# A change to a kernel

A Trainium2 kernel in raw Bass. Each change is traced through the code before it is run; then its result is given, and at the end why.

## The inputs

From the reference program:

~~~python
D_MODEL = 1024
BATCH = 1
SEQ = 512
DEPTH = 1
LRU_WIDTH = 512
LRU_BLOCKS = 8
LRU_BLOCK_DIM = LRU_WIDTH // LRU_BLOCKS
LRU_CONV = 4
LRU_C = 8.0
N_HEADS = 8
HEAD_DIM = 64
ATT_WIDTH = N_HEADS * HEAD_DIM
MIX_WIDTH = LRU_WIDTH + ATT_WIDTH
IN_WIDTH = 2 * LRU_WIDTH + 3 * ATT_WIDTH
MOBA_BLOCK = 256
MOBA_TOPK = 3
Q_CHUNK = 32
D_FF = 3072
FFN_CONV = 3
PLE_DIM = 256
EPS = 1e-6
NEG = -1e30
kernel_name = "hymba_rglru_moba_convffn_ple"
_drawn_inputs = setup_inputs
def setup_inputs(seed: int = 0) -> dict:
    key = jax.random.key(seed)
    ks = jax.random.split(key, 24)
    f32 = jnp.float32
    def nrm(k, shape, scale):
        return jax.random.normal(k, shape, f32) * scale
    def gain(k, shape):
        return 1.0 + 0.05 * jax.random.normal(k, shape, f32)
    u = jax.random.uniform(ks[9], (DEPTH, LRU_WIDTH), f32, 0.9, 0.999)
    a0 = u ** (1.0 / LRU_C)
    lru_lambda = jnp.log(a0) - jnp.log1p(-a0)
    return {
        "x": nrm(ks[0], (BATCH, SEQ, D_MODEL), 1.0),
        "p": nrm(ks[1], (DEPTH, BATCH, SEQ, PLE_DIM), 1.0),
        "ln_mix": gain(ks[2], (DEPTH, D_MODEL)),
        "w_in": nrm(ks[3], (DEPTH, D_MODEL, IN_WIDTH), D_MODEL ** -0.5),
        "conv_w": nrm(ks[4], (DEPTH, LRU_CONV, LRU_WIDTH), LRU_CONV ** -0.5),
        "conv_b": nrm(ks[5], (DEPTH, LRU_WIDTH), 0.01),
        "gate_a_w": nrm(ks[6], (DEPTH, LRU_BLOCKS, LRU_BLOCK_DIM, LRU_BLOCK_DIM), LRU_BLOCK_DIM ** -0.5),
        "gate_a_b": nrm(ks[7], (DEPTH, LRU_WIDTH), 0.01),
        "gate_x_w": nrm(ks[8], (DEPTH, LRU_BLOCKS, LRU_BLOCK_DIM, LRU_BLOCK_DIM), LRU_BLOCK_DIM ** -0.5),
        "gate_x_b": nrm(ks[10], (DEPTH, LRU_WIDTH), 0.01),
        "lru_lambda": lru_lambda,
        "q_gain": gain(ks[11], (DEPTH, HEAD_DIM)),
        "k_gain": gain(ks[12], (DEPTH, HEAD_DIM)),
        "w_out": nrm(ks[13], (DEPTH, MIX_WIDTH, D_MODEL), MIX_WIDTH ** -0.5),
        "ln_ffn": gain(ks[14], (DEPTH, D_MODEL)),
        "w_up": nrm(ks[15], (DEPTH, D_MODEL, 2 * D_FF), D_MODEL ** -0.5),
        "ffn_conv_w": nrm(ks[16], (DEPTH, FFN_CONV, D_FF), FFN_CONV ** -0.5),
        "ffn_conv_b": nrm(ks[17], (DEPTH, D_FF), 0.01),
        "w_down": nrm(ks[18], (DEPTH, D_FF, D_MODEL), D_FF ** -0.5),
        "ln_ple": gain(ks[19], (DEPTH, D_MODEL)),
        "w_ple_gate": nrm(ks[20], (DEPTH, D_MODEL, D_MODEL), D_MODEL ** -0.5),
        "w_ple_proj": nrm(ks[21], (DEPTH, PLE_DIM, D_MODEL), PLE_DIM ** -0.5),
    }
def setup_inputs(seed=0):
    import zlib
    import numpy as np
    out = dict(_drawn_inputs(seed))
    spreads = {}
    factors = {'gate_a_b': 64.0,
     'gate_x_b': 60.922,
     'q_gain': 6.474,
     'k_gain': 7.162,
     'ffn_conv_b': 8.0,
     'ln_ple': 7.356,
     'conv_b': 2.798}
    for name, (base, spread) in spreads.items():
        noise = np.random.default_rng([zlib.crc32(name.encode()), seed]).standard_normal(out[name].shape)
        drawn = base * np.exp(spread * noise) if base else spread * noise
        out[name] = __import__('jax').numpy.asarray(drawn.astype(out[name].dtype))
    for name, factor in factors.items():
        out[name] = (out[name] * factor).astype(out[name].dtype)
    return out
~~~

## The kernel

This version passes the check below. Parts that the changes do not touch are left out, as marked.

~~~python
from contextlib import ExitStack
import concourse.bass as bass
from concourse import mybir
F32 = mybir.dt.float32
F32R = mybir.dt.float32r
I32 = mybir.dt.int32
ALU = mybir.AluOpType
ACT = mybir.ActivationFunctionType
AX = mybir.AxisListType
P = 128
T = 512
TT = T // P
D = 1024
KD = D // P
LRU = 512
LT = LRU // P
HEADS = 8
DH = 64
PAIRS = HEADS // 2
FF = 3072
FT = FF // P
# ... lines 22 to 24 left out
RING = 4
CW = 1024
KB = 1024
C_XL = 0
C_GL = C_XL + LT
C_Q = C_GL + LT
C_K = C_Q + 4
C_V = C_K + 4
# ... lines 33 to 40 stand in the diff
V_LN_MIX, V_CONV_W, V_CONV_B, V_BA, V_BX, V_LAM = 0, 8, 24, 28, 32, 40
V_LN_FFN, V_LN_PLE, V_QG, V_KG, NA = 44, 52, 60, 61, 62
V_FCW, V_FCB, NB = NA, NA + 3 * FT, 4 * FT
NV = NA + NB
# ... lines 45 to 53 left out
    for half, tiles in enumerate(halves):
# ... lines 55 to 60 left out
STEPS = 2 * PAIRS
V_ORDER = (0, 1, 2, 3)
TURNED = [(0, 0, 512, (0,)), (512, 1, 512, (1, 3)), (1024, 2, 256, (2,))]
PV_BANK = 7
TEND = 0
FILL_BANK = [2, 3, 7, 3, 3, 3, 3, 3]
OA_BANK = [3, 4, 5, 6, 0, 1, 2, 7]
# ... lines 68 to 73 stand in the diff
    with ExitStack() as ctx:
        arena = 203 * KB
        base = [nc.sbuf_base + 31 & ~31]
        def at(name, shape, offset, dt=F32):
            return nc.alloc_sbuf_tensor_at(name, shape, dt, offset=base[0] + offset)
        def sem(name):
            return ctx.enter_context(nc.semaphore(name))
        raw = [at(f"raw{s}", [P, CW], 4 * KB * s) for s in range(RING)]
        whi = [at(f"whi{s}", [P, CW], 4 * KB * (4 + s), F32R) for s in range(RING)]
        wlo = [at(f"wlo{s}", [P, CW], 4 * KB * (8 + s), F32R) for s in range(RING)]
        res = at("res", [P, KD, T], 48 * KB)
        uhi = at("uhi", [P, KD, T], 64 * KB, F32R)
        ulo = at("ulo", [P, KD, T], 80 * KB, F32R)
        BIG = 96 * KB
# ... lines 88 to 100 left out
        qT = [at("qThi", [P, PAIRS, T], BIG + 76 * KB, F32R), at("qTlo", [P, PAIRS, T], 207 * KB, F32R)]
        kT = [at(f"kT{p}", [P, 2, T], off * KB, F32R) for p, off in enumerate((180, 184, 96, 100))]
        k_more = [None] + [at(f"k_more{p}", [P, 2, T], off * KB, F32R) for p, off in ((1, 188), (2, 215), (3, 192))]
        q_spare = [None, k_more[1][:, 0, :], k_more[1][:, 1, :], k_more[2][:, 0, :]]
        gw = at("gw", [P, LT, P], BIG + 92 * KB)
        gwlo = at("gwlo", [P, LT, P], BIG + 92 * KB, F32R)
# ... lines 107 to 119 stand in the diff
        acc = at("acc", [P, T], 202 * KB)
        C0 = 204 * KB
        ident = at("ident", [P, P], C0)
        ones = at("ones", [P, P], C0 + 512)
        ones_r = at("ones_r", [P, P], C0 + 2560, F32R)
        vec = at("vec", [P, NV], C0 + 1024)
# ... lines 126 to 130 left out
        diag_hi, diag_lo = at("diag_hi", [P, T], TMP + 6 * KB, F32R), at("diag_lo", [P, T], TMP + 4 * KB, F32R)
        acc_hi, acc_lo = at("acc_hi", [P, T], TMP, F32R), at("acc_lo", [P, T], TMP + 2 * KB, F32R)
        rstd_hi = at("rstd_hi", [P, TT], C0 + 1728, F32R)
        lead = at("lead", [P, KD + 2 * P], TMP + 6 * KB)
# ... lines 135 to 142 stand in the diff
        lam4 = vec[:, V_LAM:V_LAM + LT]
        spe4 = at("spe4", [P, LT], C0 + 2304)
        hb12 = at("hb12", [P, 3 * LT], C0 + 2336)
        assert C0 + 2560 + 512 <= 207 * KB and base[0] + 219 * KB <= nc.sbuf_usable_end
        def parts(st):
# ... lines 148 to 154 stand in the diff
        w_hi, w_lo = sem("w_hi"), sem("w_lo")
        chunk_done = sem("chunk_done")
        x_in = [sem(f"x_in{j}") for j in range(TT)]
        vec_in, gw_in, p_in = sem("vec_in"), sem("gw_in"), sem("p_in")
        half_in = [sem(f"half_in{k}") for k in range(KD + 1)]
        half_hi, half_lo, xl_done = sem("half_hi"), sem("half_lo"), sem("xl_done")
        wg_ok = sem("wg_ok")
        ident_ok, dist_ok, pool_step = sem("ident_ok"), sem("dist_ok"), sem("pool_step")
        sp_step, sp_ok = sem("sp_step"), sem("sp_ok")
        exp_lam, exp_ok_lru, row_sq = sem("exp_lam"), sem("exp_ok_lru"), sem("row_sq")
        u_hi, u_lo = sem("u_hi"), sem("u_lo")
# ... lines 166 to 172 left out
        den_ok, lru_step, y_ok, y_hi, y_lo = (sem(n) for n in ("den_ok", "lru_step", "y_ok", "y_hi", "y_lo"))
# ... lines 174 to 179 left out
        low_ok = sem("low_ok")
        v_rows, s_mid, v_hi, v_lo, qg_ok = sem("v_rows"), sem("s_mid"), sem("v_hi"), sem("v_lo"), sem("qg_ok")
        s_done, logit_ok, exp_ok, rinv_ok, prob_ok, top_ok = (
            sem(n) for n in ("s_done", "logit_ok", "exp_ok", "rinv_ok", "prob_ok", "top_ok"))
        pt_done, prT_hi, prT_lo, pv_done = (sem(n) for n in ("pt_done", "prT_hi", "prT_lo", "pv_done"))
        pv_moved, att_ok, att_hi, att_lo = (sem(n) for n in ("pv_moved", "att_ok", "att_hi", "att_lo"))
        half_done = sem("half_done")
# ... lines 187 to 194 stand in the diff
        block = ctx.enter_context(nc.Block())
        @block.sync
        def _(sp):
# ... lines 198 to 203 stand in the diff
            def load_slab(k):
                sp.dma_start(res[:, k, :], x_t[:, k, :]).then_inc(slab_in[k], 16)
            def load_x(j):
                sp.dma_start(xtok[:, j, :], x[j * P:(j + 1) * P, :]).then_inc(x_in[j], 16)
            def load_half(k):
                half_cols = slice((k % 2) * LRU, (k % 2 + 1) * LRU)
                sp.dma_start(raw[k // 2][:, half_cols], weights[(k // 2) * P:(k // 2 + 1) * P, half_cols]).then_inc(half_in[k], 16)
# ... lines 211 to 257 left out
            def key_twice(p):
                sp.wait_ge(k_out[p - 1], 32)
                sp.dma_start(kT[p][lower, :, :].bitcast(F32), kT[p][upper, :, :].bitcast(F32)).then_inc(k_two[p - 1], 16)
# ... lines 261 to 263 left out
            load(C_OA + 1, (C_OA + 1) % RING)
            key_out(3)
            key_twice(2)
# ... lines 267 to 279 stand in the diff
            sp.wait_ge(fin_ok, KD)
            sp.dma_start(out[:, KD - 1, T // 2:T], fin[:, KD - 1, T // 2:T]).then_inc(out_done, 16)
            sp.wait_ge(out_done, 16 * (KD + 1))
        @block.gpsimd
        def _(pool):
# ... lines 285 to 290 left out
            pool.wait_ge(pool_step, 2)
            nc.gpsimd.tensor_copy(dist[:, :], iota[:, :]).then_inc(pool_step, 1)
            pool.wait_ge(pool_step, 3)
# ... lines 294 to 300 stand in the diff
            for n in range(KD + 1):
                k = max(n - 1, 0)
                w = slice(n * 2 * P if n else P, (n + 1) * 2 * P) if n < 2 else slice((k % 2) * LRU, (k % 2 + 1) * LRU)
                pool.wait_ge(half_hi, n + 1)
                nc.gpsimd.tensor_tensor(wlo[k // 2][:, w], raw[k // 2][:, w] if n else lead[:, KD + P:KD + 2 * P],
                                        whi[k // 2][:, w].bitcast(F32), ALU.subtract).then_inc(half_lo, 1)
# ... lines 307 to 328 left out
            pool.wait_ge(prob_ok, 10)
            both_parts(C_OA + 2, 2)
            att_split(1)
# ... lines 332 to 341 stand in the diff
            nc.gpsimd.tensor_tensor(fin[:, KD - 1, left], sg[:, KD - 1, left], res[:, KD - 1, left], ALU.add).then_inc(left_out, 1)
        @block.scalar
        def _(act):
            act.dma_start(lead[:, :], lead_in[:, :]).then_inc(half_in[0], 16)
            def hi_part(c, s, use_done=True):
                act.wait_ge(raw_in[s], (c - s) * (16 // RING) if not isinstance(c, int) else 16 * (c // RING))
                if use_done:
                    act.wait_ge(chunk_done, c - (RING - 1))
                nc.scalar.activation(whi[s][:, :], raw[s][:, :], ACT.Copy).then_inc(w_hi, 1)
# ... lines 351 to 355 left out
            def norm_x(c):
                act.wait_ge(slab_in[c], 16)
                nc.scalar.activation(uhi[:, c, :], res[:, c, :], ACT.Copy,
                                     scale=lead[:, c:c + 1]).then_inc(u_hi, 1)
# ... lines 360 to 382 left out
            for j in range(TT):
                nc.scalar.activation(diag_hi[:, j * P:(j + 1) * P], ident[:, :], ACT.Copy,
                                     scale=rstd_hi[:, j:j + 1].bitcast(F32)).then_inc(diag_ok, 1)
# ... lines 386 to 389 left out
            def tap(m):
                act.wait_ge(xs_ok, m + 1)
                nc.scalar.activation(bank[m][:, :], lq[:, m, :], ACT.Identity,
                                     bias=vec[:, V_CONV_B + m:V_CONV_B + m + 1],
                                     scale=vec[:, V_CONV_W + 3 * LT + m:V_CONV_W + 3 * LT + m + 1]).then_inc(tap_ok, 1)
# ... lines 395 to 492 left out
            for n, j in enumerate(V_ORDER):
# ... lines 494 to 497 left out
                nc.scalar.activation(vs[:, j, :, 0:DH], bank[j][:, :].rearrange("p (h d) -> p h d", d=DH), ACT.Copy,
                                     scale=rstd1[:, j:j + 1]).then_inc(v_hi, 1)
# ... lines 500 to 531 left out
            def norm_hi(m):
                act.wait_ge(res_add, m + 1)
                nc.scalar.activation(uhi[:, m, :], res[:, m, :], ACT.Copy,
                                     scale=vec[:, m + V_LN_FFN:m + V_LN_FFN + 1]).then_inc(u_hi, 1)
# ... lines 536 to 547 left out
                square(m)
            hi_part(C_UP + RING, 0)
            hi_part(C_UP + RING + 1, 1)
# ... lines 551 to 590 stand in the diff
                else:
                    act.wait_ge(chunk_done, C_PP + 1)
                nc.scalar.activation(pp[:, t, :], mbank[t][:, :], ACT.Copy).then_inc(pp_ok, 1)
# ... lines 594 to 610 left out
        def _(dve):
# ... lines 612 to 861 left out
            def split_sum(n):
                dve.wait_ge(acc_ok, n * KD)
                V.tensor_copy(acc_hi[:, :], acc[:, :]).then_inc(acc_split, 1)
                dve.wait_ge(acc_split, 2 * n - 1)
                V.tensor_tensor(acc_lo[:, :], acc[:, :], acc_hi[:, :].bitcast(F32), ALU.subtract).then_inc(acc_split, 1)
            split_sum(1)
            dve.wait_ge(sos_done, 1)
            V.tensor_scalar(rbc[:, :], mbank[7][:, :], 1.0 / D, EPS, ALU.mult, ALU.add).then_inc(ms_ok, 1)
# ... lines 870 to 918 stand in the diff
            dve.wait_ge(std_ok, 3)
            V.reciprocal(rbc[:, :], rbc[:, :]).then_inc(rbc_ok, 1)
            dve.wait_ge(rbc_ok, 3)
            def scale_gate(m, c):
                V.tensor_tensor(sg[:, m, c], mbank[m][:, c], rbc[:, c], ALU.mult).then_inc(gate_ok, 1)
# ... lines 924 to 944 left out
            V.tensor_tensor(sg[:, KD - 1, halves[0]], sg[:, KD - 1, halves[0]], mbank[3][:, 0:T // 2], ALU.mult).then_inc(mul_ok, 1)
            dve.wait_ge(last_done, 2)
            finish(KD, KD - 1, halves[1], mbank[4][:, 0:T // 2])
        @block.tensor
        def _(pe):
            mm = nc.tensor.matmul
            def three(o, ahi, alo, bhi, blo, start, stop):
                mm(o, ahi, bhi, start=start, stop=False)
# ... lines 953 to 959 stand in the diff
                    w = slice((w0 + k) * P, (w0 + k + 1) * P)
                    last = three(o, whi[s][:, w], wlo[s][:, w], vhi[:, k0 + k, :], vlo[:, k0 + k, :],
                                 start and k == 0, stop and k == n_k - 1)
                if done:
                    last.then_inc(chunk_done, 1)
            def tokens(c, s, o, vhi, vlo, k0, start, stop, rows=None, between=None):
                pe.wait_ge(w_lo, c - (RING - 1))
                for j in range(TT):
                    for k in range(2):
                        t, w = slice(j * P, (j + 1) * P), slice(k * T, (k + 1) * T)
                        last = three(o[j][:, :], vhi[:, k0 + k, t], vlo[:, k0 + k, t], whi[s][:, w], wlo[s][:, w],
# ... lines 971 to 977 left out
            def x_lru(k):
                s = k // 2
                w = [slice((k % 2) * LRU + m * P, (k % 2) * LRU + (m + 1) * P) for m in range(LT)]
                first = 0
                if k == 0:
# ... lines 983 to 985 left out
                    first = 1
# ... lines 987 to 996 left out
                for m in range(first, LT):
                    if k == 0 and m == 2:
                        pe.wait_ge(half_lo, 2)
                    last = mm(bank[m][:, :], wlo[s][:, w[m]], uhi[:, k, :], start=False, stop=False)
                if k % 2:
                    last.then_inc(chunk_done, 1)
            def x_lru_last(m):
                for k in (KD - 2, KD - 1):
# ... lines 1005 to 1008 left out
                    last = three(bank[m][:, :], whi[3][:, w], wlo[3][:, w], uhi[:, k, :], ulo[:, k, :], False, k == KD - 1)
# ... lines 1010 to 1143 left out
            def out_att(s, tiles):
                pe.wait_ge(w_lo, C_OA + s - (RING - 1))
                for k, half in sorted(((k, half) for k in tiles for half in range(2)), key=lambda o: (o[0] // 2, o[1])):
# ... lines 1147 to 1151 left out
                    last = three(bank[OA_BANK[2 * s + half]][:, :], whi[s][:, w], wlo[s][:, w],
# ... lines 1153 to 1192 left out
            def channel_sum(k):
                if k == 4:
                    pe.wait_ge(acc_split, 2)
                    mm(mbank[7][:, :], ones_r[:, :], acc_hi[:, :], start=True, stop=False)
                    mm(mbank[7][:, :], ones_r[:, :], acc_lo[:, :], start=False, stop=True).then_inc(sos_done, 1)
            for s in range(2, 4):
                channels(C_UP + s, s, mbank[s][:, :], uhi, ulo, 0, KD, True, True,
                         before=channel_sum if s == 3 else None)
            for s in range(4):
# ... lines 1202 to 1230 stand in the diff
            def gate_first(k):
                pe.wait_ge(u_lo, 2 * KD + k + 1)
            def channel_sum_3(k):
                if k == 0:
                    pe.wait_ge(acc_split, 4)
                    mm(mbank[7][:, :], ones_r[:, :], acc_hi[:, :], start=True, stop=False)
                    mm(mbank[7][:, :], ones_r[:, :], acc_lo[:, :], start=False, stop=True).then_inc(sos_done, 1)
# ... lines 1238 to 1246 stand in the diff
            pe.wait_ge(ms_ok, 3)
            channels(C_PG + KD - 1, (C_PG + KD - 1) % RING, mbank[KD - 1][:, :], uhi, ulo, 0, KD, True, True)
            for half in range(2):
                pe.wait_ge(gate_ok, TT + half)
                project(C_PQ % RING, TT - 1, mbank[TT - 1 + half][:, 0:T // 2],
                        slice(half * (T // 2), (half + 1) * (T // 2))).then_inc(last_done, 1)
def kernel(**inputs):
# ... lines 1254 to 1258 left out
    def chunk(w, r0, nk, c0, width):
        return w[r0:r0 + nk * P, c0:c0 + width].reshape(nk, P, width).transpose(1, 0, 2).reshape(P, nk * width)
    def columns(v):
        return v.reshape(-1, P).T
    w_in, w_out, w_up, w_down, w_pp, w_pg = (a[n] for n in ("w_in", "w_out", "w_up", "w_down", "w_ple_proj", "w_ple_gate"))
    chunks = [chunk(w_in, 2 * s * P, 2, 0, LRU) for s in range(LT)]
# ... lines 1265 to 1272 stand in the diff
    vectors = [columns(a["ln_mix"]), columns(a["conv_w"]), columns(a["conv_b"]), columns(a["gate_a_b"]), np.concatenate([a["gate_x_b"].reshape(2 * LT, DH).T] * 2),
               columns(a["lru_lambda"]), columns(a["ln_ffn"]), columns(a["ln_ple"]),
               np.concatenate([a["q_gain"]] * 2)[:, None], np.concatenate([a["k_gain"]] * 2)[:, None],
               columns(a["ffn_conv_w"]), columns(a["ffn_conv_b"])]
    gates = np.zeros((P, LT, P), np.float32)
    for b in range(2 * LT):
        e, m = b % 2, b // 2
        pair = (a["gate_a_w"][b], a["gate_x_w"][b])
# ... lines 1281 to 1285 left out
    for name, v in packed.items():
        v = np.ascontiguousarray(v)
        arrays[f"in_{name}"] = v
        args.append(nc.dram_tensor(f"in_{name}", list(v.shape), mybir.dt.from_np(v.dtype), kind="ExternalInput").ap())
# ... lines 1290 to 1293 left out
~~~

## The check

Each version is built for the chip and then run in the instruction-level simulator with its race detector on. The run must end, and the outputs must be finite and agree with the reference within bounds. A version can fail by a data race, a semaphore race, a deadlock, NaN or inf, wrong values, a read of memory that it has not written, or a refusal by the build. The simulator fills memory that was never written with NaN and refuses most reads of bytes that still belong to an earlier tile.

## Change 1, to the kernel above

~~~diff
--- before.py
+++ after.py
@@ -33,8 +33,10 @@
 C_OL = C_V + 4
 C_OA = C_OL + 4
 C_UP = C_OA + 4
-C_DN = C_UP + 2 * FT
-C_PP = C_DN + 3 * KD
+PHASES = 3
+PH_CHUNKS = 2 * FT // PHASES + KD
+PH_PAIRS = FT // PHASES // 2
+C_PP = C_UP + PHASES * PH_CHUNKS
 C_PG = C_PP + 1
 C_PQ = C_PG + KD
 N_CHUNKS = C_PQ + 1
@@ -68,6 +70,20 @@
 S_OFF = {3: 0, 2: 512, 0: 896, 1: 1024}
 PT_OFF = {0: 0, 1: 512, 3: 896, 2: 1024}
 S_COLS = 1280
+DOWN = [(0, 0), (1, 0), (0, 1), (1, 1), (2, 0), (2, 1), (3, 0), (3, 1)]
+HALF = T // 2
+B11, B22, T6, T7, T4, T3, T1 = range(7)
+def up_chunk(f, half):
+    return C_UP + f // 8 * PH_CHUNKS + f % 8 * 2 + half
+def down_chunk(n):
+    return C_UP + n // KD * PH_CHUNKS + 16 + n % KD
+def down_index(c):
+    ph, i = divmod(c - C_UP, PH_CHUNKS)
+    return ph * KD + i - 16 if 0 <= ph < PHASES and i >= 16 else None
+def whole_count(c):
+    if c < C_UP:
+        return c - (RING - 1)
+    return c - (RING - 1) - KD * min((c - C_UP) // PH_CHUNKS, PHASES)
 def slope(h):
     return 2.0 ** (-8.0 * (h + 1) / HEADS)
 def build(nc, x, x_t, p_t, lead_in, weights, vectors, gates, out):
@@ -107,13 +123,18 @@
         gwhi = at("gwhi", [P, LT, P], BIG + 56 * KB, F32R)
         xchi = at("xchi", [P, 2, T], BIG + 84 * KB, F32R)
         xclo = at("xclo", [P, 2, T], BIG + 88 * KB, F32R)
-        acthi = at("acthi", [P, FT, T], BIG, F32R)
-        actlo = at("actlo", [P, FT, T], BIG + 48 * KB, F32R)
+        ahi = at("ahi", [P, PH_PAIRS, 7, HALF], BIG, F32R)
+        alo = at("alo", [P, PH_PAIRS, 7, HALF], BIG + 28 * KB, F32R)
+        xhi = [at(f"xhi{s}", [P, 3 * HALF], BIG + (56 + 3 * s) * KB, F32R) for s in range(RING)]
+        xlo = [at(f"xlo{s}", [P, 3 * HALF], BIG + (68 + 3 * s) * KB, F32R) for s in range(RING)]
+        ws = [at(f"ws{b}", [P, 5, HALF], off * KB) for b, off in enumerate((176, 181, 186, 212))]
         pp = at("pp", [P, KD - TT, T], BIG + 16 * KB)
         sg = at("sg", [P, KD, T], BIG + 32 * KB)
         fin = at("fin", [P, KD, T], BIG + 48 * KB)
         TMP = 192 * KB
         tmp = at("tmp", [P, 4, T], TMP)
+        yq = at("yq", [P, 4, HALF], TMP + 4 * KB)
+        ts = at("ts", [P, 5, HALF], 207 * KB)
         iota = at("iota", [P, T], TMP, I32)
         rbc = at("rbc", [P, T], 200 * KB)
         dist = at("dist", [P, T], 202 * KB)
@@ -135,8 +156,8 @@
         wg = at("wg", [P, P], 211 * KB)
         junk = [at("junk0", [P, D], TMP + 2 * KB), at("junk1", [P, D], 207 * KB)]
         ptok = at("ptok", [P, 2, T], 207 * KB)
-        pThi = at("pThi", [P, 2, T], 211 * KB, F32R)
-        pTlo = at("pTlo", [P, 2, T], 215 * KB, F32R)
+        pThi = at("pThi", [P, 2, T], 176 * KB, F32R)
+        pTlo = at("pTlo", [P, 2, T], 181 * KB, F32R)
         ss1, rstd1 = (small[:, 4 * i:4 * i + 4] for i in range(2))
         rstd_lo = small[:, 12:16]
         z4, az4, e4, w4, s4, q4, h4 = (small[:, 16 + 4 * i:20 + 4 * i] for i in range(7))
@@ -148,7 +169,10 @@
             return score_tiles(st)
         def parts_upto(st):
             return sum(len(parts(i)) for i in range(st))
-        bank = [ctx.enter_context(nc.psum_tensor(f"bank{i}", [P, 512], F32)) for i in range(8)]
+        psum = ctx.enter_context(nc.psum_tensor("psum", [P, 8 * 512], F32))
+        bank = [psum[:, 512 * i:512 * (i + 1)] for i in range(8)]
+        cell = psum[:, :].rearrange("p (b w) -> p b w", w=HALF)
+        SETS = ((0, 1, 3, 4), (2, 5, 6, 7))
         mbank = [bank[i] for i in (3, 4, 0, 1, 2, 5, 6, 7)]
         slab_in = [sem(f"slab_in{k}") for k in range(KD)]
         raw_in = [sem(f"raw_in{s}") for s in range(RING)]
@@ -187,8 +211,10 @@
         part_ok = sem("part_ok")
         res_add = sem("res_add")
         sqr, acc_ok, sos_done = sem("sqr"), sem("acc_ok"), sem("sos_done")
-        g_out, f_tap, f_conv, f_gelu, v_out, f_prod, act_hi, act_lo = (
-            sem(n) for n in ("g_out", "f_tap", "f_conv", "f_gelu", "v_out", "f_prod", "act_hi", "act_lo"))
+        g_out, f_tap, f_conv, f_gelu, v_out, f_prod, t_ok, act_hi, act_lo = (
+            sem(n) for n in ("g_out", "f_tap", "f_conv", "f_gelu", "v_out", "f_prod", "t_ok", "act_hi", "act_lo"))
+        w_sum, s1_ok, d_hi, d_lo, d_step = (sem(n) for n in ("w_sum", "s1_ok", "d_hi", "d_lo", "d_step"))
+        x_low = [sem(f"x_low{s}") for s in range(RING)]
         p_hi, p_lo, pp_done, pp_ok = (sem(n) for n in ("p_hi", "p_lo", "pp_done", "pp_ok"))
         last_done, left_out = sem("last_done"), sem("left_out")
         gate_ok, sig_ok, mul_ok, fin_ok, out_done = (sem(n) for n in ("gate_ok", "sig_ok", "mul_ok", "fin_ok", "out_done"))
@@ -198,6 +224,11 @@
             def load(c, s):
                 if isinstance(c, int) and c < 2 * RING:
                     sp.wait_ge(half_lo, 2 * (c - RING) + 3)
+                elif isinstance(c, int) and down_index(c - RING) is not None:
+                    sp.wait_ge(d_lo, 2 * (down_index(c - RING) + 1))
+                    sp.wait_ge(w_sum, 2 * (down_index(c - RING) + 1))
+                elif isinstance(c, int):
+                    sp.wait_ge(w_lo, whole_count(c - RING))
                 else:
                     sp.wait_ge(w_lo, c - (2 * RING - 1))
                 sp.dma_start(raw[s][:, :], weights[bass.ds(c * P, P), :]).then_inc(raw_in[s], 16)
@@ -267,13 +298,11 @@
             load(C_OA + 2, (C_OA + 2) % RING)
             key_twice(3)
             load(C_OA + 3, (C_OA + 3) % RING)
-            sp.wait_ge(s_done, 2 * STEPS)
-            sp.dma_start(ptok[:, :, :], p_t[:, :, :]).then_inc(p_in, 16)
-            with sp.Fori(C_UP // RING, N_CHUNKS // RING) as i:
-                for s in range(RING):
-                    load(i * RING + s, s)
-            for c in range(N_CHUNKS // RING * RING, N_CHUNKS):
+            for c in range(C_UP, N_CHUNKS):
                 load(c, c % RING)
+                if c == C_PP + 1:
+                    sp.wait_ge(act_lo, 2 * PHASES * PH_PAIRS)
+                    sp.dma_start(ptok[:, :, :], p_t[:, :, :]).then_inc(p_in, 16)
             for m in range(KD - 1):
                 sp.wait_ge(fin_ok, m + 1)
                 sp.dma_start(out[:, m, :], fin[:, m, :]).then_inc(out_done, 16)
@@ -294,7 +323,7 @@
             nc.gpsimd.affine_select(out=dist[:, :], in_=dist[:, :], compare_op=ALU.is_ge, fill=NEG, base=T - P,
                                     pattern=[[-1, T]], channel_multiplier=1).then_inc(dist_ok, 1)
             def lo_part(c, s):
-                pool.wait_ge(w_hi, c - (RING - 1))
+                pool.wait_ge(w_hi, whole_count(c) if isinstance(c, int) else c - (RING - 1))
                 nc.gpsimd.tensor_tensor(wlo[s][:, 0:CW // 2], raw[s][:, 0:CW // 2], whi[s][:, 0:CW // 2].bitcast(F32), ALU.subtract)
                 nc.gpsimd.tensor_tensor(wlo[s][:, CW // 2:CW], raw[s][:, CW // 2:CW], whi[s][:, CW // 2:CW].bitcast(F32),
                                         ALU.subtract).then_inc(w_lo, 1)
@@ -332,10 +361,34 @@
             pool.wait_ge(prob_ok, 14)
             both_parts(C_OA + 3, 3)
             att_split(2)
-            with pool.Fori(C_UP // RING, N_CHUNKS // RING) as i:
-                for s in range(RING):
-                    lo_part(s + i * RING, s)
-            for c in range(N_CHUNKS // RING * RING, N_CHUNKS):
+            def first_sum(n):
+                c = down_chunk(n)
+                s, quarter = c % RING, raw[c % RING][:, :].rearrange("p (b w) -> p b w", w=HALF)
+                pool.wait_ge(raw_in[s], 16 * (c // RING))
+                if n >= RING:
+                    pool.wait_ge(x_low[n % RING], 16 * (n // RING))
+                nc.gpsimd.tensor_tensor(ws[n % RING][:, 4, :], quarter[:, 2, :], quarter[:, 3, :], ALU.add).then_inc(s1_ok, 1)
+            def down_low(n):
+                s = down_chunk(n) % RING
+                pool.wait_ge(d_hi, 4 * n + 1)
+                nc.gpsimd.tensor_tensor(wlo[s][:, 0:CW // 2], raw[s][:, CW // 2:CW], whi[s][:, 0:CW // 2].bitcast(F32),
+                                        ALU.subtract).then_inc(d_lo, 1)
+                pool.wait_ge(d_hi, 4 * n + 2)
+                nc.gpsimd.tensor_tensor(wlo[s][:, CW // 2:CW], ws[n % RING][:, 0:2, :].rearrange("p b w -> p (b w)"),
+                                        whi[s][:, CW // 2:CW].bitcast(F32), ALU.subtract).then_inc(d_lo, 1)
+                pool.wait_ge(d_hi, 4 * n + 4)
+                pool.dma_start(xlo[s][:, :], ws[n % RING][:, 2:5, :].rearrange("p b w -> p (b w)"), accum_op=ALU.add).then_inc(x_low[s], 16)
+            for ph in range(PHASES):
+                for i in range(16):
+                    if i == 14:
+                        first_sum(KD * ph)
+                    c = C_UP + ph * PH_CHUNKS + i
+                    lo_part(c, c % RING)
+                for i in range(KD):
+                    if i < KD - 1:
+                        first_sum(KD * ph + i + 1)
+                    down_low(KD * ph + i)
+            for c in range(C_PP, N_CHUNKS):
                 lo_part(c, c % RING)
             left = slice(0, T // 2)
             pool.wait_ge(mul_ok, KD)
@@ -551,40 +604,80 @@
             hi_part(C_UP + RING + 2, 2)
             act.wait_ge(ms_ok, 2)
             nc.scalar.activation(rbc[:, :], rbc[:, :], ACT.Sqrt).then_inc(std_ok, 1)
-            def mlp(it, early=False):
-                for t in range(2):
-                    f = it * 2 + t
-                    c = it * 4 + (C_UP + 2 * t)
-                    if not early:
-                        hi_part(c + RING, 2 * t)
-                    act.wait_ge(g_out, f + 1)
-                    nc.scalar.activation(tmp[:, 2 + t, :], tmp[:, t, :], ACT.Identity, bias=0.0,
-                                         scale=vec[:, bass.ds(f + (V_FCW + 2 * FT), 1)]).then_inc(f_tap, 1)
-                    if not early:
-                        hi_part(c + RING + 1, 2 * t + 1)
-                    act.wait_ge(f_conv, f * 2 + 2)
-                    nc.scalar.activation(tmp[:, 2 + t, :], tmp[:, 2 + t, :], ACT.Gelu_apprx_tanh,
-                                         bias=vec[:, bass.ds(f + V_FCB, 1)]).then_inc(f_gelu, 1)
-                    if early and t == 0:
-                        hi_part(c + RING + 3, 3)
-                    act.wait_ge(f_prod, f + 1)
-                    act.wait_ge(chunk_done, C_UP)
-                    nc.scalar.activation(acthi[:, f, :], tmp[:, 2 + t, :], ACT.Copy).then_inc(act_hi, 1)
-            mlp(0, early=True)
-            with act.Fori(1, FT // 2) as it:
-                mlp(it)
-            for k in range(2):
-                act.wait_ge(p_in, 16)
-                nc.scalar.activation(pThi[:, k, :], ptok[:, k, :], ACT.Copy).then_inc(p_hi, 1)
-            with act.Fori(0, 2) as i:
-                for m in range(4):
-                    for s in range(3):
-                        hi_part(i * 12 + (C_DN + RING + 3 * m + s), (3 * m + s) % RING)
-                    act.wait_ge(acc_ok, i * 4 + (KD + m - 1))
-                    act.wait_ge(res_add, i * 4 + (KD + m + 1))
-                    nc.scalar.activation(uhi[:, i * 4 + m, :], res[:, i * 4 + m, :], ACT.Copy,
-                                         scale=vec[:, bass.ds(i * 4 + (V_LN_PLE + m), 1)]).then_inc(u_hi, 1)
-                    nc.scalar.activation(tmp[:, 2 + m % 2, :], res[:, i * 4 + m, :], ACT.Square).then_inc(sqr, 1)
+            def tap_up(f):
+                act.wait_ge(g_out, f + 1)
+                nc.scalar.activation(tmp[:, 2 + f % 2, :], tmp[:, f % 2, :], ACT.Identity, bias=0.0,
+                                     scale=vec[:, f + V_FCW + 2 * FT:f + V_FCW + 2 * FT + 1]).then_inc(f_tap, 1)
+            def gelu_up(f):
+                act.wait_ge(f_conv, f * 2 + 2)
+                nc.scalar.activation(tmp[:, 2 + f % 2, :], tmp[:, 2 + f % 2, :], ACT.Gelu_apprx_tanh,
+                                     bias=vec[:, f + V_FCB:f + V_FCB + 1]).then_inc(f_gelu, 1)
+            def act_pair(pair):
+                act.wait_ge(f_prod, 2 * pair + 2)
+                act.wait_ge(chunk_done, C_UP + pair // PH_PAIRS * PH_CHUNKS)
+                nc.scalar.activation(ahi[:, pair % PH_PAIRS, 0:2, :], yq[:, 0:4:3, :], ACT.Copy).then_inc(act_hi, 1)
+                act.wait_ge(t_ok, 3 * (pair + 1))
+                nc.scalar.activation(ahi[:, pair % PH_PAIRS, 2:7, :], ts[:, :, :], ACT.Copy).then_inc(act_hi, 1)
+            def down_high(n):
+                c = down_chunk(n)
+                s, sums = c % RING, ws[n % RING][:, :, :].rearrange("p b w -> p (b w)")
+                act.wait_ge(raw_in[s], 16 * (c // RING))
+                act.wait_ge(chunk_done, c - (RING - 1))
+                nc.scalar.activation(whi[s][:, 0:CW // 2], raw[s][:, CW // 2:CW], ACT.Copy).then_inc(d_hi, 1)
+                act.wait_ge(w_sum, 2 * n + 1)
+                nc.scalar.activation(whi[s][:, CW // 2:CW], sums[:, 0:2 * HALF], ACT.Copy).then_inc(d_hi, 1)
+                act.wait_ge(w_sum, 2 * n + 2)
+                act.wait_ge(s1_ok, n + 1)
+                nc.scalar.activation(xhi[s][:, :], sums[:, 2 * HALF:5 * HALF], ACT.Copy).then_inc(d_hi, 1)
+                act.wait_ge(d_hi, 4 * n + 3)
+                nc.scalar.activation(xlo[s][:, :], xhi[s][:, :].bitcast(F32), ACT.Copy, scale=-1.0).then_inc(d_hi, 1)
+            def high(c):
+                if down_index(c) is None:
+                    hi_part(c, c % RING)
+                else:
+                    down_high(down_index(c))
+            def norm_ple(j):
+                act.wait_ge(d_step, 6 * (4 * (PHASES - 1) + j + 1))
+                for m in (2 * j, 2 * j + 1):
+                    nc.scalar.activation(uhi[:, m, :], res[:, m, :], ACT.Copy,
+                                         scale=vec[:, V_LN_PLE + m:V_LN_PLE + m + 1]).then_inc(u_hi, 1)
+                    act.wait_ge(acc_ok, KD + m - 1)
+                    nc.scalar.activation(tmp[:, 2 + m % 2, :], res[:, m, :], ACT.Square).then_inc(sqr, 1)
+            for ph in range(PHASES):
+                for p in range(PH_PAIRS):
+                    pair = ph * PH_PAIRS + p
+                    f, c = 2 * pair, up_chunk(2 * pair, 0)
+                    if pair:
+                        high(c + RING)
+                    tap_up(f)
+                    if pair:
+                        high(c + RING + 1)
+                    gelu_up(f)
+                    high(c + RING + (2 if pair else 3))
+                    tap_up(f + 1)
+                    if pair and p < PH_PAIRS - 1:
+                        high(c + RING + 3)
+                    gelu_up(f + 1)
+                    if p == PH_PAIRS - 1:
+                        high(c + RING + 3)
+                    act_pair(pair)
+                for i in range(KD):
+                    high(down_chunk(ph * KD + i) + RING)
+                    if ph == PHASES - 1:
+                        if i == 3:
+                            norm_ple(0)
+                        elif i == 4:
+                            norm_ple(1)
+                        elif i == 5:
+                            act.wait_ge(p_in, 16)
+                            act.wait_ge(x_low[0], 16 * 2 * PHASES)
+                            act.wait_ge(d_lo, 2 * (PHASES * KD - 3))
+                            for k in range(2):
+                                nc.scalar.activation(pThi[:, k, :], ptok[:, k, :], ACT.Copy).then_inc(p_hi, 1)
+                        elif i == 6:
+                            norm_ple(2)
+                        elif i == 7:
+                            norm_ple(3)
             def keep_pp(t):
                 if t < TT - 1:
                     act.wait_ge(pp_done, t + 1)
@@ -870,49 +963,132 @@
             dve.wait_ge(std_ok, 2)
             V.reciprocal(rbc[:, :], rbc[:, :]).then_inc(rbc_ok, 1)
             dve.wait_ge(rbc_ok, 2)
-            def mlp(it, first, b0=0):
-                for t in range(2):
-                    f = it * 2 + t
-                    c = it * 4 + (C_UP + 2 * t)
-                    g, y = tmp[:, t, :], tmp[:, 2 + t, :]
-                    dve.wait_ge(chunk_done, c + 1)
-                    if not first:
-                        dve.wait_ge(f_prod, f - 1)
-                    V.tensor_tensor(g, mbank[b0 + 2 * t][:, :], rbc[:, :], ALU.mult).then_inc(g_out, 1)
-                    dve.wait_ge(f_tap, f + 1)
-                    for k in range(1, 3):
-                        V.scalar_tensor_tensor(y[:, k:T], g[:, 0:T - k], vec[:, bass.ds(f + (V_FCW + (2 - k) * FT), 1)],
-                                               y[:, k:T], ALU.mult, ALU.add).then_inc(f_conv, 1)
-                        dve.wait_ge(f_conv, f * 2 + k)
-                    dve.wait_ge(chunk_done, c + 2)
-                    V.tensor_tensor(g, mbank[b0 + 2 * t + 1][:, :], rbc[:, :], ALU.mult).then_inc(v_out, 1)
-                    dve.wait_ge(v_out, f + 1)
-                    dve.wait_ge(f_gelu, f + 1)
-                    V.tensor_tensor(y, g, y, ALU.mult).then_inc(f_prod, 1)
-                    dve.wait_ge(act_hi, f + 1)
-                    V.tensor_tensor(actlo[:, f, :], y, acthi[:, f, :].bitcast(F32), ALU.subtract).then_inc(act_lo, 1)
-            mlp(0, True)
-            mlp(1, False, 4)
-            with dve.Fori(2, FT // 2) as it:
-                mlp(it, False)
-            def down(i, m):
-                dve.wait_ge(chunk_done, i * 12 + (C_DN + 3 * m + 3))
-                V.tensor_tensor(res[:, i * 4 + m, :], res[:, i * 4 + m, :], mbank[4 + m][:, :], ALU.add).then_inc(res_add, 1)
-                dve.wait_ge(u_hi, i * 4 + (2 * KD + m + 1))
-                V.scalar_tensor_tensor(ulo[:, i * 4 + m, :], res[:, i * 4 + m, :], vec[:, bass.ds(i * 4 + (V_LN_PLE + m), 1)],
-                                       uhi[:, i * 4 + m, :].bitcast(F32), ALU.mult, ALU.subtract).then_inc(u_lo, 1)
-                dve.wait_ge(sqr, i * 4 + (KD + m + 1))
-                dve.wait_ge(acc_ok, i * 4 + (KD + m))
-                V.tensor_tensor(acc[:, :], acc[:, :], tmp[:, 2 + m % 2, :], ALU.add).then_inc(acc_ok, 1)
+            def up_gate(f):
+                g = tmp[:, f % 2, :]
+                dve.wait_ge(chunk_done, up_chunk(f, 0) + 1)
+                if f >= 2:
+                    dve.wait_ge(f_prod, f - 1)
+                V.tensor_tensor(g, mbank[4 * (f // 2 % 2) + 2 * (f % 2)][:, :], rbc[:, :], ALU.mult).then_inc(g_out, 1)
+            def up_conv(f):
+                g, y = tmp[:, f % 2, :], tmp[:, 2 + f % 2, :]
+                dve.wait_ge(f_tap, f + 1)
+                for k in range(1, 3):
+                    w = f + V_FCW + (2 - k) * FT
+                    V.scalar_tensor_tensor(y[:, k:T], g[:, 0:T - k], vec[:, w:w + 1], y[:, k:T], ALU.mult, ALU.add).then_inc(f_conv, 1)
+                    dve.wait_ge(f_conv, f * 2 + k)
+            def up_value(f):
+                dve.wait_ge(chunk_done, up_chunk(f, 1) + 1)
+                V.tensor_tensor(tmp[:, f % 2, :], mbank[4 * (f // 2 % 2) + 2 * (f % 2) + 1][:, :], rbc[:, :], ALU.mult).then_inc(v_out, 1)
+            def up_product(f):
+                g, y = tmp[:, f % 2, :], tmp[:, 2 + f % 2, :]
+                dve.wait_ge(v_out, f + 1)
+                dve.wait_ge(f_gelu, f + 1)
+                V.tensor_tensor(y, g, y, ALU.mult).then_inc(f_prod, 1)
+            def pair_sums(pair):
+                dve.wait_ge(f_prod, 2 * pair + 2)
+                if pair:
+                    dve.wait_ge(act_lo, 2 * pair)
+                V.tensor_tensor(ts[:, 0:2, :], yq[:, 0:4:2, :], yq[:, 1:4:2, :], ALU.add).then_inc(t_ok, 1)
+                V.tensor_tensor(ts[:, 2:4, :], yq[:, 0:2, :], yq[:, 2:4, :], ALU.subtract).then_inc(t_ok, 1)
+                V.tensor_tensor(ts[:, 4, :], yq[:, 0, :], yq[:, 3, :], ALU.add).then_inc(t_ok, 1)
+            def low_plain(pair):
+                dve.wait_ge(act_hi, 2 * pair + 1)
+                V.tensor_tensor(alo[:, pair % PH_PAIRS, 0:2, :], yq[:, 0:4:3, :], ahi[:, pair % PH_PAIRS, 0:2, :].bitcast(F32),
+                                ALU.subtract).then_inc(act_lo, 1)
+            def low_sums(pair):
+                dve.wait_ge(act_hi, 2 * pair + 2)
+                dve.wait_ge(t_ok, 3 * (pair + 1))
+                V.tensor_tensor(alo[:, pair % PH_PAIRS, 2:7, :], ts[:, :, :], ahi[:, pair % PH_PAIRS, 2:7, :].bitcast(F32),
+                                ALU.subtract).then_inc(act_lo, 1)
+            def weight_sums_1(n):
+                c = down_chunk(n)
+                s, quarter = c % RING, raw[c % RING][:, :].rearrange("p (b w) -> p b w", w=HALF)
+                dve.wait_ge(raw_in[s], 16 * (c // RING))
+                if n >= RING:
+                    dve.wait_ge(d_lo, 2 * (n - RING + 1))
+                    dve.wait_ge(x_low[n % RING], 16 * (n // RING))
+                V.tensor_tensor(ws[n % RING][:, 0:2, :], quarter[:, 0:2, :], quarter[:, 2:4, :], ALU.subtract).then_inc(w_sum, 1)
+            def weight_sums_2(n):
+                quarter = raw[down_chunk(n) % RING][:, :].rearrange("p (b w) -> p b w", w=HALF)
+                V.tensor_tensor(ws[n % RING][:, 2:4, :], quarter[:, 0:2, :], quarter[:, 3:1:-1, :], ALU.add).then_inc(w_sum, 1)
+            def combine(n):
+                j = n % 4
+                r = res[:, 2 * j:2 * j + 2, :].rearrange("p m (h w) -> p (m h) w", w=HALF)
+                b0, b1, b2, b3 = SETS[j % 2]
+                dve.wait_ge(chunk_done, down_chunk(n // 4 * KD + DOWN.index((j, 1))) + 1)
+                def add(k, at_, src, op):
+                    if k >= 2:
+                        dve.wait_ge(d_step, 6 * n + k)
+                    return V.tensor_tensor(r[:, at_, :], r[:, at_, :], src, op).then_inc(d_step, 1)
+                def both(b, half):
+                    return cell[:, 2 * b + half, :].unsqueeze(1).to_broadcast([P, 2, HALF])
+                corners = slice(0, 4, 3)
+                add(0, slice(1, 3), cell[:, 2 * b0 + 1:2 * b1 + 1:2 * (b1 - b0) - 1, :], ALU.add)
+                add(1, corners, both(b3, 0), ALU.add)
+                add(2, slice(0, 3, 2), both(b1, 1), ALU.subtract)
+                add(3, slice(1, 4, 2), cell[:, 2 * b0:2 * b0 + 2, :], ALU.add)
+                add(4, corners, cell[:, 2 * b2:2 * b2 + 2, :], ALU.add)
+                add(5, corners, cell[:, 2 * b0:2 * b1 + 1:2 * (b1 - b0), :], ALU.subtract)
+            def finish_ple(j):
+                for m in (2 * j, 2 * j + 1):
+                    dve.wait_ge(u_hi, 2 * KD + m + 1)
+                    V.scalar_tensor_tensor(ulo[:, m, :], res[:, m, :], vec[:, V_LN_PLE + m:V_LN_PLE + m + 1],
+                                           uhi[:, m, :].bitcast(F32), ALU.mult, ALU.subtract).then_inc(u_lo, 1)
+                    dve.wait_ge(sqr, KD + m + 1)
+                    dve.wait_ge(acc_ok, KD + m)
+                    V.tensor_tensor(acc[:, :], acc[:, :], tmp[:, 2 + m % 2, :], ALU.add).then_inc(acc_ok, 1)
+            dve.wait_ge(acc_ok, KD)
+            for ph in range(PHASES):
+                n0 = ph * KD
+                for p in range(PH_PAIRS):
+                    pair = ph * PH_PAIRS + p
+                    f = 2 * pair
+                    last = p == PH_PAIRS - 1
+                    up_gate(f)
+                    if p:
+                        low_sums(pair - 1)
+                    up_conv(f)
+                    up_value(f)
+                    up_product(f)
+                    if p >= 2:
+                        weight_sums_1(n0 + 2 * p - 4)
+                        weight_sums_2(n0 + 2 * p - 4)
+                    up_gate(f + 1)
+                    up_conv(f + 1)
+                    if p >= 2:
+                        weight_sums_1(n0 + 2 * p - 3)
+                        weight_sums_2(n0 + 2 * p - 3)
+                    up_value(f + 1)
+                    up_product(f + 1)
+                    pair_sums(pair)
+                    low_plain(pair)
+                weight_sums_1(n0 + 4)
+                low_sums(pair)
+                weight_sums_2(n0 + 4)
+                if ph == PHASES - 1:
+                    V.memset(acc[:, :], 0.0).then_inc(lru_step, 1)
+                    dve.wait_ge(lru_step, n_step[0] + 1)
+                weight_sums_1(n0 + 5)
+                weight_sums_2(n0 + 5)
+                combine(4 * ph)
+                weight_sums_1(n0 + 6)
+                weight_sums_2(n0 + 6)
+                combine(4 * ph + 1)
+                weight_sums_1(n0 + 7)
+                weight_sums_2(n0 + 7)
+                if ph < PHASES - 1:
+                    combine(4 * ph + 2)
+                    combine(4 * ph + 3)
+            finish_ple(0)
+            combine(4 * ph + 2)
+            finish_ple(1)
+            dve.wait_ge(x_low[1], 16 * 2 * PHASES)
             for k in range(2):
                 dve.wait_ge(p_hi, k + 1)
                 V.tensor_tensor(pTlo[:, k, :], ptok[:, k, :], pThi[:, k, :].bitcast(F32), ALU.subtract).then_inc(p_lo, 1)
-            dve.wait_ge(acc_ok, KD)
-            V.memset(acc[:, :], 0.0).then_inc(lru_step, 1)
-            dve.wait_ge(lru_step, n_step[0] + 1)
-            with dve.Fori(0, 2) as i:
-                for m in range(4):
-                    down(i, m)
+            combine(4 * ph + 3)
+            finish_ple(2)
+            finish_ple(3)
             split_sum(2)
             dve.wait_ge(sos_done, 2)
             V.tensor_scalar(rbc[:, :], mbank[7][:, :], 1.0 / D, EPS, ALU.mult, ALU.add).then_inc(ms_ok, 1)
@@ -953,7 +1129,7 @@
                 mm(o, ahi, blo, start=False, stop=False)
                 return mm(o, alo, bhi, start=False, stop=stop)
             def channels(c, s, o, vhi, vlo, k0, n_k, start, stop, w0=0, done=True, before=None):
-                pe.wait_ge(w_lo, c - (RING - 1))
+                pe.wait_ge(w_lo, whole_count(c))
                 for k in range(n_k):
                     if before:
                         before(k)
@@ -1202,29 +1378,59 @@
                 if s == 3:
                     pe.wait_ge(ms_ok, 2)
                 channels(C_UP + 4 + s, s, mbank[4 + s][:, :], uhi, ulo, 0, KD, True, True)
-            with pe.Fori(2, FT // 2) as it:
+            def up_pair(pair):
+                ph, p = divmod(pair, PH_PAIRS)
                 for t in range(2):
                     for half in range(2):
-                        s = 2 * t + half
-                        pe.wait_ge((g_out, v_out)[half], it * 2 + (t - 1))
-                        channels(it * 4 + (C_UP + s), s, mbank[s][:, :], uhi, ulo, 0, KD, True, True)
-            pe.wait_ge(g_out, FT - 1)
-            pe.wait_ge(v_out, FT - 1)
-            with pe.Fori(0, 2) as i:
-                for m in range(4):
-                    pe.wait_ge(res_add, i * 4 + (KD + m - 3))
-                    for s in range(3):
-                        pe.wait_ge(act_lo, 8 * (s + 1))
-                        channels(i * 12 + (C_DN + 3 * m + s), (3 * m + s) % RING, mbank[4 + m][:, :], acthi, actlo,
-                                 8 * s, 8, s == 0, s == 2)
+                        f = 2 * pair + t
+                        c = up_chunk(f, half)
+                        if p >= 2:
+                            pe.wait_ge((g_out, v_out)[half], f - 3)
+                        elif t == 0 and half == 0:
+                            pe.wait_ge(d_step, 6 * (4 * (ph - 1) + 3 + p))
+                        channels(c, c % RING, mbank[4 * (p % 2) + 2 * t + half][:, :], uhi, ulo, 0, KD, True, True)
+            def down(n):
+                ph, i = divmod(n, KD)
+                j, h = DOWN[i]
+                s = down_chunk(n) % RING
+                if h == 0 and j < 2:
+                    pe.wait_ge(g_out, 8 * ph + 6 + 2 * j)
+                    pe.wait_ge(v_out, 8 * ph + 6 + 2 * j)
+                elif h == 0:
+                    pe.wait_ge(d_step, 6 * (4 * ph + j - 1))
+                b0, b1, b2, b3 = SETS[j % 2]
+                products = ((2 * b2, whi, wlo, 3, T7), (2 * b2 + 1, whi, wlo, 2, T6), (2 * b0 + 1, whi, wlo, 0, T3),
+                            (2 * b1 + 1, whi, wlo, 1, T4), (2 * b0, xhi, xlo, 5, B22), (2 * b1, xhi, xlo, 4, B11),
+                            (2 * b3, xhi, xlo, 6, T1))
+                pe.wait_ge(d_lo, 2 * (n + 1))
+                pe.wait_ge(act_lo, 2 * (PH_PAIRS * ph + 2 * h + 2))
+                begun = set()
+                for at_, high, low, q, x in products:
+                    if q == 5:
+                        pe.wait_ge(x_low[s], 16 * (n // RING + 1))
+                    for k in range(2):
+                        w = slice((q % 4) * HALF + k * P, (q % 4) * HALF + (k + 1) * P)
+                        first = h == 0 and at_ // 2 not in begun
+                        begun.add(at_ // 2)
+                        last = three(cell[:, at_, :], high[s][:, w], low[s][:, w], ahi[:, 2 * h + k, x, :], alo[:, 2 * h + k, x, :],
+                                     first, h == 1 and k == 1)
+                last.then_inc(chunk_done, 1)
+            for pair in range(2, PH_PAIRS):
+                up_pair(pair)
+            for ph in range(PHASES):
+                for n in range(KD * ph, KD * (ph + 1)):
+                    down(n)
+                if ph < PHASES - 1:
+                    for pair in range(PH_PAIRS * (ph + 1), PH_PAIRS * (ph + 2)):
+                        up_pair(pair)
             def project(s, t, o, c):
                 for k in range(2):
                     w = slice(k * T + t * P, k * T + (t + 1) * P)
                     last = three(o, whi[s][:, w], wlo[s][:, w], pThi[:, k, c], pTlo[:, k, c], k == 0, k == 1)
                 return last
             pe.wait_ge(p_lo, 2)
-            pe.wait_ge(v_out, FT)
-            pe.wait_ge(w_lo, C_PP - (RING - 1))
+            pe.wait_ge(d_step, 6 * (4 * PHASES - 1))
+            pe.wait_ge(w_lo, whole_count(C_PP))
             for t in range(TT):
                 last = project(C_PP % RING, t, mbank[t][:, :], slice(0, T))
                 last.then_inc(pp_done if t < TT - 1 else chunk_done, 1)
@@ -1238,9 +1444,11 @@
             for m in range(KD - 1):
                 if m < TT:
                     pe.wait_ge(pp_ok, m + 1)
+                else:
+                    pe.wait_ge(d_step, 24 * PHASES)
                 channels(C_PG + m, (C_PG + m) % RING, mbank[m][:, :], uhi, ulo, 0, KD, True, True,
                          before={0: gate_first, 1: channel_sum_3}.get(m))
-            pe.wait_ge(w_lo, C_PQ - (RING - 1))
+            pe.wait_ge(w_lo, whole_count(C_PQ))
             for t in range(TT - 1):
                 pe.wait_ge(gate_ok, t + 1)
                 project(C_PQ % RING, t, mbank[t][:, :], slice(0, T)).then_inc(pp_done, 1)
@@ -1265,8 +1473,12 @@
     chunks += [chunk(w_in, 0, KD, LRU + m * P, P) for m in range(LT)]
     chunks += [chunk(w_in, 2 * s * P, 2, 2 * LRU + t * T, T) for t in range(3) for s in range(4)]
     chunks += [chunk(w_out, part * LRU, LT, s * 2 * P, 2 * P) for part in range(2) for s in range(4)]
-    chunks += [chunk(w_up, 0, KD, half * FF + f * P, P) for f in range(FT) for half in range(2)]
-    chunks += [chunk(w_down, s * D, KD, m * P, P) for m in range(KD) for s in range(3)]
+    for ph in range(PHASES):
+        chunks += [chunk(w_up, 0, KD, half * FF + f * P, P) for f in range(8 * ph, 8 * (ph + 1)) for half in range(2)]
+        for j, h in DOWN:
+            quarters = w_down.reshape(PHASES, 2, 2, 2, P, D // HALF, 2, P)[ph, h, :, :, :, j]
+            chunks.append(np.concatenate([quarters[:, e, :, m].transpose(1, 0, 2).reshape(P, 2 * P)
+                                          for e, m in ((0, 1), (1, 0), (0, 0), (1, 1))], axis=1))
     chunks += [chunk(w_pp, 0, 2, 0, T)]
     chunks += [chunk(w_pg, 0, KD, m * P, P) for m in range(KD)]
     chunks += [chunk(w_pp, 0, 2, T, T)]
~~~

### Trace

**Step 1. Hunks in order.**
- Constants: `C_UP`=28, `PH_CHUNKS`=24, `PH_PAIRS`=4, `C_PP`=100, `N_CHUNKS`=110.
- Helpers: `DOWN`, `HALF`=256, `up_chunk`, `down_chunk`, `down_index`, `whole_count`.
- SBUF: `ahi`, `alo`, `xhi`, `xlo`, `ws`, `yq`, `ts` are new; `pThi`, `pTlo` move.
- PSUM: one [128, 4096] tensor, views `bank` and `cell`, `SETS`.
- Semaphores: `t_ok`, `w_sum`, `s1_ok`, `d_hi`, `d_lo`, `d_step`, `x_low`.
- SP: new `load` waits, loop unrolled, `ptok` load moved.
- Pool: `first_sum`, `down_low` with an accumulating DMA.
- ACT: `act_pair`, `down_high`, `norm_ple`.
- DVE: `pair_sums`, `low_*`, `weight_sums_*`, `combine`, `finish_ple`.
- PE: `up_pair`, `down`, tail waits.
- Host: `w_down` packed in quarters.

**Step 2. Layout in KiB.** `ahi` is 4·7·256·4 B = 28: 96–124. `alo` 124–152, `xhi` 152–164, `xlo` 164–176, `ws` 176–191 and 212–217, `ts` 207–212, `yq` 196–200. The top stays under the asserted 219. `yq` covers exactly `tmp[:, 2:4, :]`, taken up in step 7.

**Step 3. Counts.** `down_chunk(0)`=44, `down_chunk(8)`=68, `down_chunk(23)`=99, so the slot equals `n % 4`. `whole_count(28)`=25, `whole_count(52)`=49−8=41, `whole_count(100)`=97−24=73. Pool makes 16 `w_lo` increments per phase: chunk 43 gives 40, chunk 52 gives 41. These agree.

Can `load(48)` overwrite `raw[0]` early? It waits `d_lo` 2 and `w_sum` 2. `d_lo` follows `d_hi` 1, ACT's read of `raw`. `first_sum(0)` precedes `down_low(0)` on Pool. The Trainium skill, "GPSIMD Engine Reference", says an instruction completes when all eight cores are done and each core starts the next instruction after its share of the previous one. So `d_lo` covers that read too.

**Step 4. Algebra.** The quarters are q0=A21, q1=A12, q2=A11, q3=A22, and `yq` holds B11, B12, B21, B22.
- `ts`: B11+B12, B21+B22, B11−B21, B12−B22, B11+B22.
- `ws`: A21−A11, A12−A22, A21+A22, A12+A11, A11+A22.
- Cells: `2*b2`=M7, `2*b2+1`=M6, `2*b0+1`=M3, `2*b1+1`=−M4, `2*b0`=M5, `2*b1`=M2, `2*b3`=M1.

The `add(0)` slice is 1:3:1 for set 0 and 5:11:5 for set 1, picking M3 and M2. The six adds give r0=M1+M4+M7−M5, r1=M3+M5, r2=M2+M4, r3=M1+M3+M6−M2. These are the four Strassen blocks. Adds 0 and 1 write disjoint rows, and adds 2–5 wait `d_step` `6 * n + k`.

**Step 5. PSUM.** Two groups share a bank: does the second clear the first? `first = h == 0 and at_ // 2 not in begun` sets `start` once per bank. The Trainium skill, "PSUM — Partial Sum Buffer", gives this idiom for disjoint columns: the later group finds its bits clear and overwrites.

`mbank[0:4]` is banks 3, 4, 0, 1 (set 0), and `mbank[4:8]` is set 1.
- `down(0)` waits `g_out`/`v_out` 6, so pair 2 has left set 0. `down(1)` waits 8.
- `down(4)` waits `d_step` 6 (`combine(0)`), `down(6)` waits 12.
- `up_pair(4)` waits 18, `up_pair(5)` waits 24. For p≥2, `f - 3` frees the bank of tile f−4.
- `project` waits 66, which releases set 0, and m≥4 waits 72.

No bank is open to two engines. Each `combine` add has a single PSUM input.

**Step 6. Cycle search.** `weight_sums_1(0)` needs chunk 44. That needs `w_lo` of chunk 40, which needs ACT's `high(40)` at the start of pair 2 and `chunk_done` 37: reachable. `high(46)` needs `w_sum` 5–6, issued after `up_product(6)`, and `gelu_up(6)` precedes it on ACT. `down(2)` needs `act_lo` 8. `low_sums(3)` sits behind `weight_sums_1(4)`, which needs `x_low[0]` 16 and `d_lo` 2, both fed by `high(44)` and neither by `down(2)`.

In the last phase `high(99)` needs `weight_sums(23)`, behind `combine(9)`, behind `down(19)`, whose weights came from `high(95)`. `norm_ple(1)` waits `acc_ok` 9 from `finish_ple(0)`, which needs only `norm_ple(0)`. Every wait traced can be met.

**Step 7. Writer under each new name.**
- `ts`: three DVE writes cover rows 0–4 before `t_ok` `3 * (pair + 1)`.
- `ws`: DVE writes rows 0–3 and Pool row 4, met by `w_sum` and `s1_ok`.
- `xlo`: ACT writes −hi before `d_hi` `4 * n + 4` releases the accumulating DMA.
- `ahi`, `alo`: written before `act_lo`.
- `yq`: allocated as its own tensor, `yq = at("yq", [P, 4, HALF], TMP + 4 * KB)`.

Who writes `yq`? Its uses are `yq[:, 0:4:3, :]` in `act_pair` and `low_plain` and the inputs of `pair_sums`, all reads. The values come from `V.tensor_tensor(y, g, y, ALU.mult)` with `y = tmp[:, 2 + f % 2, :]`. The name is new, so the omitted unchanged lines cannot write it. By contrast, `cell` is a rearranged view of `psum` and keeps its tensor.

At pair 0, once `f_prod` reaches 2, `pair_sums(0)` and `act_pair(0)` read bytes 196–200 KiB through `yq` while `tmp` wrote them last. The timing is ordered and the values would be right. The read is still one of bytes that belong to another tile, which the simulator refuses, and it happens on every schedule.

**Step 8. Reuse of bytes.**
- `ts` rewrite waits `act_lo` `2 * pair`, which follows `act_hi`.
- `ahi` rewrite in phase 1 waits `chunk_done` 52, after all eight down chunks.
- `tap_up(2)` rewrites `tmp[:, 2, :]` after `g_out` 3, from `up_gate(2)`, behind `low_plain(0)` in DVE's FIFO queue.
- `ws[0]` rewrite at n=4 waits `d_lo` 2 and `x_low[0]` 16.
- `ptok` over `ts` waits `act_lo` 24.
- `pThi` over `ws[0]` waits `x_low[0]` 96 and `d_lo` 42, the last use at n=20. `pTlo` over `ws[1]` waits `x_low[1]` 96.

Each `x_low` slot has one DMA in flight, since the next follows `chunk_done` through `down_high`. ACT's removed `res_add` waits are replaced by `d_step` 54 onward in `norm_ple`.

**Step 9. Legality.** The DMA from F32 `ws` into F32R `xlo` casts and accumulates. The Trainium skill, "DMA: Bandwidth & Descriptors", puts both on the GpSimd queue, where it is issued. On combining the two, the Trainium skill does not say. `quarter[:, 3:1:-1, :]` and the `to_broadcast` step only along the free dimension. Pool touches no PSUM. The attention lines that last use 176–217 KiB are left out.

**Step 10. Weighing.** Counts, algebra, banks and waits close. A build refusal of the casting accumulate would come first, but no printed line establishes it. The read through `yq` at pair 0 is certain on every schedule and precedes all down-projection work, so it ranks above any possible race there. The expected first failure is the refused read of bytes still held by `tmp`. A pass would need the simulator to accept that alias.

Verdict before the run: it reads memory that it has not written, or goes out of bounds (chance of passing: 30 in 100).

### Result

The version read memory that it had not written, or went out of bounds.

~~~text
RuntimeError: Attempt to read data for sbuf tensor yq_115 (id: 72) accessed memory that's potentially conflicting with
  - tmp_114 (line 94, 
~~~

## Trying a fix

Step 7 already found this fault. `yq_115` is its separately allocated `yq`, and `tmp_114` is `tmp`, the last writer of 196–200 KiB. The message is cut after `(line 94, `. Making `yq` a view of `tmp[:, 2:4, :]` covers every read in `act_pair`, `pair_sums` and `low_plain`.

~~~diff
--- before.py
+++ after.py
@@ -134,5 +134,5 @@
         TMP = 192 * KB
         tmp = at("tmp", [P, 4, T], TMP)
-        yq = at("yq", [P, 4, HALF], TMP + 4 * KB)
+        yq = tmp[:, 2:4, :].rearrange("p m (h w) -> p (m h) w", w=HALF)
         ts = at("ts", [P, 5, HALF], 207 * KB)
         iota = at("iota", [P, T], TMP, I32)
~~~

The view names the same four 256-column quarters in the same order, so addresses, counts and the space total stay unchanged, and the tensor that is read is the one written. `combine` uses the same rearrangement on `res`. The hidden risk is everything after pair 0: the casting accumulate into `xlo`, the shared PSUM banks and the final reuse of `ws`. The traced waits close, so a pass is likelier than not. Chance of passing: 80 in 100.

The patched version stopped with an error in the simulator.

~~~text
RuntimeError: I-5082: start=False matmul into psum outside an open accumulation group in that PSUM bank (none started, already stopped, or the data belongs to another group): missing start=True?
~~~

### A second try, on top of the first

The first fault is gone: `yq_115` no longer appears, and another fault that it hid now shows. The message names `I-5082`, a `start=False` matmul into a PSUM bank with no open group; it names no line or bank. `down` likely issues it. `first` opens one group per bank, but `h == 1 and k == 1` stops it for every product. In bank `b2` T7 is stopped before T6 adds with `start=False`; T3 is stopped before B22 in `b0`, and T4 before B11 in `b1`. The second cell therefore finds the group already stopped. One stop per bank is needed, on its final matmul: q is 2 for `b2`, 5 for `b0`, 4 for `b1` and 6 for `b3`. Extra starts would clear the neighbouring cell's bits. The shared `products` loop mends both sets and all phases.

~~~diff
--- before.py
+++ after.py
@@ -1414,5 +1414,5 @@
                         begun.add(at_ // 2)
                         last = three(cell[:, at_, :], high[s][:, w], low[s][:, w], ahi[:, 2 * h + k, x, :], alo[:, 2 * h + k, x, :],
-                                     first, h == 1 and k == 1)
+                                     first, h == 1 and k == 1 and q in (2, 4, 5, 6))
                 last.then_inc(chunk_done, 1)
             for pair in range(2, PH_PAIRS):
~~~

Each bank now has one start at h = 0 and one stop after its last write at h = 1, so no `start=False` matmul follows the stop. Instruction counts and semaphores are unchanged. The main risk is a simulator that keeps groups per cell: T6, B22 and B11 at h = 0 would then still lack a start of their own. The casting accumulate and the later phases may hide further faults, but the bank wording favours this repair. Chance of passing: 72 in 100.

The patched version passed the check.

The run passes. It shows that the second stop was due to the placing of the group's end, and that the checker takes cells sharing one open group. Both patches only quiet the check: the view keeps the addresses, and `stop` has no observable effect on trn2, so the program does the same as before, though the version was not run on a chip. Order, overlap and every part of the change are kept.

## Why change 1 failed

Two rules of the simulator decide the case, and each comes from its message. Most reads of bytes are allowed only through the tensor that last wrote them. A `start=False` matmul, as this kernel issues it, needs a group that is still open in its PSUM bank.

Before the change, `acthi` and `actlo` were filled by reading `y` under the name `tmp`, the name it was written under. Each down-projection bank `mbank[4 + m]` held one output of full width, started at `s == 0` and stopped at `s == 2`, after its last product. The change put two cells in a bank and stopped at each cell's end.

On a chip neither fault alters the values. The code puts both names on the same bytes and orders the reads behind `f_prod` at `2 * pair + 2`. A stop leaves the written bits set, and the single start per bank lets the second cell's first matmul overwrite and its later ones add. Only the checker objects (chip not run).

The trace in hindsight. Step 7 decided the first fault: it asked who writes `yq`, found reads only, and traced the values to `tmp`. Step 5 holds on `start`, once per bank, but did not follow `stop`; there the second fault lay, hidden until the first was mended. Step 9 left the last use of 176–217 KiB to attention lines left out. The build did not refuse the casting, accumulating DMA into `xlo`, since the simulator ran already on the first version. The patched version then ran to the end with outputs within bounds, which bears out the algebra of step 4, and neither the waits of step 6 nor the reuse of step 8 gave a deadlock or a race.

To carry over. When a change in raw Bass gives live data a new shape, make it a view of the tensor that writes the bytes; most reads through a new named tensor that did not write them are refused by the simulator. When it puts several outputs that accumulate at the same time in one PSUM bank on the same quadrants, check both ends of the shared accumulation group: one start, on its first matmul, and, with matmuls issued as here, the stop only on its last.
